# A change to a kernel

A Trainium2 kernel in Tile. Each change is traced through the code before it is run; then its result is given, and at the end why.

## The inputs

From the reference program:

~~~python
D_MODEL = 2048
BATCH = 1
SEQ = 256
DEPTH = 2
MIX_WIDTH = D_MODEL
DN_HEADS = 8
DN_HEAD_DIM = (MIX_WIDTH // 2) // DN_HEADS
DN_WIDTH = DN_HEADS * DN_HEAD_DIM
CONV_K = 4
CHUNK = 64
AT_HEAD_DIM = 64
AT_Q_HEADS = (MIX_WIDTH - DN_WIDTH) // AT_HEAD_DIM
AT_KV_HEADS = 2
AT_WIDTH = AT_Q_HEADS * AT_HEAD_DIM
AT_KV_WIDTH = AT_KV_HEADS * AT_HEAD_DIM
WINDOW = 128
ROPE_THETA = 10000.0
COL_SIZES = (3 * DN_WIDTH, DN_WIDTH, DN_HEADS, DN_HEADS, AT_WIDTH, AT_KV_WIDTH, AT_KV_WIDTH)
IN_COLS = 3 * DN_WIDTH + DN_WIDTH + 2 * DN_HEADS + AT_WIDTH + 2 * AT_KV_WIDTH
FFN_DIM = ((8 * D_MODEL + 3 * 256 - 1) // (3 * 256)) * 256
N_MOD = 6
EPS = 1e-6
kernel_name = "hybrid_deltanet_swa_sink_adaln_block"
_drawn_inputs = setup_inputs
def setup_inputs(seed: int = 0) -> dict:
    key = jax.random.key(seed)
    ks = jax.random.split(key, 20)
    f32 = jnp.float32
    nrm = lambda k, shp, s: jax.random.normal(k, shp, f32) * s
    return {
        "x": nrm(ks[0], (BATCH, SEQ, D_MODEL), 1.0),
        "c": nrm(ks[1], (BATCH, D_MODEL), 1.0),
        "ln_mix": 1.0 + nrm(ks[2], (DEPTH, D_MODEL), 0.02),
        "ln_ffn": 1.0 + nrm(ks[3], (DEPTH, D_MODEL), 0.02),
        "w_ada": nrm(ks[4], (DEPTH, D_MODEL, N_MOD * D_MODEL), D_MODEL ** -0.5),
        "b_ada": nrm(ks[5], (DEPTH, N_MOD * D_MODEL), 0.02),
        "w_in": nrm(ks[6], (DEPTH, D_MODEL, IN_COLS), D_MODEL ** -0.5),
        "dn_conv_w": nrm(ks[7], (DEPTH, CONV_K, 3 * DN_WIDTH), CONV_K ** -0.5),
        "dn_a_log": jnp.log(jax.random.uniform(ks[8], (DEPTH, DN_HEADS), f32, 1.0, 16.0)),
        "dn_dt_bias": jnp.log(jnp.expm1(jax.random.uniform(ks[9], (DEPTH, DN_HEADS), f32, 0.001, 0.1))),
        "dn_norm_w": 1.0 + nrm(ks[10], (DEPTH, DN_HEAD_DIM), 0.02),
        "attn_sinks": nrm(ks[11], (DEPTH, AT_Q_HEADS), 0.5),
        "w_out": nrm(ks[12], (DEPTH, MIX_WIDTH, D_MODEL), MIX_WIDTH ** -0.5),
        "w_gate_up": nrm(ks[13], (DEPTH, D_MODEL, 2 * FFN_DIM), D_MODEL ** -0.5),
        "w_down": nrm(ks[14], (DEPTH, FFN_DIM, D_MODEL), FFN_DIM ** -0.5),
        "ln_final": 1.0 + nrm(ks[15], (D_MODEL,), 0.02),
    }
def setup_inputs(seed=0):
    import zlib
    import numpy as np
    out = dict(_drawn_inputs(seed))
    spreads = {}
    factors = {'ln_mix': 3.748,
     'ln_ffn': 3.098,
     'dn_norm_w': 6.136,
     'attn_sinks': 42.515,
     'ln_final': 7.824}
    for name, (base, spread) in spreads.items():
        noise = np.random.default_rng([zlib.crc32(name.encode()), seed]).standard_normal(out[name].shape)
        drawn = base * np.exp(spread * noise) if base else spread * noise
        out[name] = __import__('jax').numpy.asarray(drawn.astype(out[name].dtype))
    for name, factor in factors.items():
        out[name] = (out[name] * factor).astype(out[name].dtype)
    return out
~~~

## The kernel

This version passes the check below. Parts that the changes do not touch are left out, as marked.

~~~python
import numpy as np
import concourse.bass as bass
import concourse.tile as tile
from concourse import mybir
F32 = mybir.dt.float32
F32R = mybir.dt.float32r
AF = mybir.ActivationFunctionType
ALU = mybir.AluOpType
PSUM = bass.MemoryType.PSUM
D, T, L, H, NH, FT = 2048, 256, 2, 8, 16, 44
KT = D // 128
NF, NB = 11, 4
EPS = 1e-6
LEVELS = (1, 2, 4, 8, 16, 32, 64)
NEG = -1e30
class Cols:
    def __init__(self):
        self.n, self.at = 0, {}
    def add(self, name, n):
        self.at[name] = (self.n, n)
        self.n += n
CONST = Cols()
for _n, _w in (("ident", 128), ("triX", 256), ("ls", 128), ("amask", 256), ("ev", 1), ("cos", 256), ("sin", 256)):
    CONST.add(_n, _w)
for _b in LEVELS:
    CONST.add(f"m{_b}", 128 // _b)
PAR = Cols()
PAR.add("ln_final", 16)
for _l in range(L):
    for _n, _w in (("ln_mix", 16), ("ln_ffn", 16), ("conv", 96), ("norm_w", 1), ("sink", 16), ("a_log", 8), ("dt", 8)):
        PAR.add(f"{_n}{_l}", _w)
def constants():
    p = np.arange(128)[:, None]
    j = np.arange(128)[None, :]
    out = {"ident": p == j, "triX": np.concatenate([j >= p, np.ones((128, 128))], 1), "ls": p > j}
    own = np.where(j <= p, 0.0, NEG)
    out["amask"] = np.concatenate([np.where(j > p, 0.0, NEG), own], 1)
    out["ev"] = -1.0 * (p % 2 == 0)
    inv = 10000.0 ** (-np.arange(32, dtype=np.float32) * np.float32(2.0) / np.float32(64))
    ang = np.arange(T, dtype=np.float32)[None, :] * inv.astype(np.float32)[np.arange(128) % 32][:, None]
    out["cos"] = np.cos(ang.astype(np.float64))
    out["sin"] = np.sin(ang.astype(np.float64)) * np.where(p % 64 < 32, -1.0, 1.0)
    for b in LEVELS:
        n = np.arange(128 // b)[None, :] % (64 // b)
        out[f"m{b}"] = -1.0 * ((p // (2 * b) == n) & ((p // b) % 2 == 1))
    return np.concatenate([np.asarray(out[k], np.float32) for k in CONST.at], 1)
class Build:
    def __init__(self, tc, sb, ps):
        self.tc, self.nc, self.sb, self.ps = tc, tc.nc, sb, ps
        self.k = 0
    def t(self, tag, shape, dt=F32, bufs=None):
        self.k += 1
        return self.sb.tile(shape, dt, tag=tag, name=f"{tag}_{self.k}", bufs=bufs)
    def big(self):
        self.k += 1
        return self.ps.tile([128, 512], F32, tag="pm", name=f"pm_{self.k}", bufs=3)
    def small(self):
        self.k += 1
        return self.ps.tile([128, 512], F32, tag="psm", name=f"psm_{self.k}", bufs=5)
P_, V_ = "P", "V"
class Steps:
    def __init__(self):
        self.live = []
    def add(self, gen, phase=V_, wait=1):
        item = [gen, phase, wait]
        self.live.append(item)
        return item
    def run(self, phase):
        for item in list(self.live):
# ... lines 70 to 76 left out
            except StopIteration:
                self.live.remove(item)
                continue
            item[1], item[2] = r if isinstance(r, tuple) else (r, 0)
    def tick(self, between=None):
        self.run(P_)
        if between:
            between()
        self.run(V_)
    def drain(self):
        while self.live:
            self.tick()
class Weights:
    AHEAD, SPLIT = 6, 2
    def __init__(self, b):
        self.b, self.units, self.got = b, [], {}
        self.loaded = self.used = 0
    def add(self, src, n):
        self.units.append((src, n))
    def load(self, upto):
        b = self.b
        while self.loaded < min(upto, len(self.units)):
            src, n = self.units[self.loaded]
            w = b.t("w", [128, 1024], bufs=4)
            b.nc.sync.dma_start(out=w[:, : n * 128], in_=src)
            self.got[self.loaded] = [w, []]
            self.loaded += 1
    def split(self, u, part):
        if u >= len(self.units):
            return
        self.load(u + 1)
        b, n = self.b, self.units[u][1]
        w, parts = self.got[u]
        if len(parts) > part:
            return
        lo, hi = 4 * part, min(n, 4 * part + 4)
        if hi <= lo:
            return
        wh = b.t("wh", [128, 4, 128], F32R, bufs=8)
        wl = b.t("wl", [128, 4, 128], F32R, bufs=8)
        wv = w[:, lo * 128 : hi * 128].rearrange("p (k c) -> p k c", c=128)
        b.nc.scalar.copy(out=wh[:, : hi - lo, :], in_=wv)
        b.nc.vector.tensor_tensor(
            out=wl[:, : hi - lo, :], in0=wv, in1=wh[:, : hi - lo, :].bitcast(F32), op=ALU.subtract
        )
        parts.append((wh, wl))
    def pair(self, u, k):
        wh, wl = self.got[u][1][k // 4]
        return wh[:, k % 4, :], wl[:, k % 4, :]
def trunk(tc, xT, bada, crow, par, con, w_in, w_ba, w_ada, w_out, w_gu, w_dn, out):
    nc = tc.nc
    with (
        tc.tile_pool(name="sb", bufs=1) as sb,
        tc.tile_pool(name="ps", bufs=1, space=PSUM) as ps,
        tc.manual_schedule(),
    ):
        b = Build(tc, sb, ps)
        S = Steps()
        pr = b.t("par", [128, PAR.n])
        cn = b.t("con", [128, CONST.n])
        x = b.t("x", [128, KT, T])
        cs = b.t("cs", [128, D])
        mod = b.t("mod", [128, L, 96])
        nc.sync.dma_start(out=cs, in_=crow)
        nc.sync.dma_start(out=mod, in_=bada)
        nc.sync.dma_start(out=pr, in_=par)
        nc.sync.dma_start(out=x[:, 0:8, :], in_=xT[:, 0:8, :])
        nc.sync.dma_start(out=x[:, 8:16, :], in_=xT[:, 8:16, :])
        nc.sync.dma_start(out=cn, in_=con)
        def P(name, lo=0, hi=None):
            a, n = PAR.at[name]
            return pr[:, a + lo : a + (n if hi is None else hi)]
        def C(name):
            a, n = CONST.at[name]
            return cn[:, a : a + n]
        ident, triX, ls = C("ident"), C("triX"), C("ls")
        tri, ones = triX[:, 0:128], triX[:, 128:256]
        one = ones[:, 0:1]
        half_c = b.t("halfc", [128, 2, 2])
        nc.vector.memset(half_c[:, 0, :], 0.5)
        nc.vector.memset(half_c[:, 1, :], -0.5)
        W = Weights(b)
        for l in range(L):
            for i in range(42):
                for u in range(2):
                    W.add(w_in[l, i][:, u * 1024 : u * 1024 + 1024], 8)
            for half in range(2):
                for c in range(KT):
                    W.add(w_out[l, half, c // 2][:, (c % 2) * 1024 : (c % 2) * 1024 + 1024], 8)
            for nb in range(NB):
                for f in range(NF):
                    for g in range(2):
                        for u in range(2):
                            W.add(w_gu[l, nb * NF + f, g][:, u * 1024 : u * 1024 + 1024], 8)
                for k in range(KT):
                    W.add(w_dn[l, nb, k][:, 0:768], 6)
                    W.add(w_dn[l, nb, k][:, 768:1408], 5)
        per_layer = len(W.units) // L
        for i in range(4):
            cv = cs[:, i * 512 : i * 512 + 512]
            th = b.t("kq", [128, 512], bufs=2)
            nc.scalar.activation(out=th, in_=cv, func=AF.Tanh, scale=0.5)
            nc.vector.tensor_scalar(out=th, in0=th, scalar1=0.5, scalar2=0.5, op0=ALU.mult, op1=ALU.add)
            nc.vector.tensor_tensor(out=cv, in0=th, in1=cv, op=ALU.mult)
        class Ada:
            def __init__(self):
                self.todo = [
                    (l, m, k, i) for l in range(L) for m in (1, 0, 2, 4, 3, 5) for k in range(KT) for i in range(2)
                ]
                self.pos = {it: n for n, it in enumerate(self.todo)}
                self.nload = self.ndone = 0
                self.tiles = {}
                e = lambda l, u: l * per_layer + u - 8
                self.due = [(64, 0), (160, e(0, 116)), (192, e(0, 160)), (352, e(1, 0)), (384, e(1, 160))]
            def want(self, u):
                lo_n, lo_u = self.due[0]
                for n, uu in self.due[1:]:
                    if u < uu:
                        return lo_n + int((n - lo_n) * (u - lo_u) / (uu - lo_u) + 0.999)
                    lo_n, lo_u = n, uu
                return lo_n
            def load(self, tag="wada", unit=0):
                l, m, k, i = self.todo[self.nload]
                w = b.t(tag, [128, 1024], bufs=4 if tag == "w" else 3)
                nc.sync.dma_start(out=w, in_=w_ada[l, m, k][:, i * 1024 : i * 1024 + 1024])
                self.tiles[self.nload] = (w, unit)
                self.nload += 1
            def compute(self, eng):
                l, m, k, i = self.todo[self.ndone]
                w, _ = self.tiles.pop(self.ndone)
                self.ndone += 1
                if i == 0:
                    self.part = b.t("n2", [128, 2], bufs=4)
                part = self.part
                ci, pi = cs[:, i * 1024 : i * 1024 + 1024], part[:, i : i + 1]
                if eng == "dve":
                    nc.vector.tensor_tensor_reduce(
                        out=w, in0=w, in1=ci, scale=1.0, scalar=0.0, op0=ALU.mult, op1=ALU.add, accum_out=pi
                    )
                else:
                    nc.gpsimd.tensor_tensor(out=w, in0=w, in1=ci, op=ALU.mult)
                    yield V_, 3
                    nc.scalar.activation(out=w, in_=w, func=AF.Copy, accum_out=pi)
                    yield V_, 1
                if i == 1:
                    at = m * 16 + k
                    nc.vector.scalar_tensor_tensor(
                        out=mod[:, l, at : at + 1], in0=part[:, 0:1], scalar=part[:, 1:2],
                        in1=mod[:, l, at : at + 1], op0=ALU.add, op1=ALU.add,
                    )
            def through(self, l, m):
                last = self.pos[l, m, KT - 1, 1]
                while self.ndone <= last:
                    if self.nload == self.ndone:
                        self.load()
                    for _ in self.compute("dve"):
                        pass
            def unit(self, u, t, ffn):
                if t == 0:
                    n = min(self.want(u + 3), len(self.todo))
                    while self.nload < n and self.nload - self.ndone < 3:
                        self.load(unit=u)
                elif t == 2 and self.nload > self.ndone and self.tiles[self.ndone][1] <= u - 2:
                    S.add(self.compute("dve" if ffn and (self.ndone // 2) % 2 else "pool"), wait=0)
        ada = Ada()
        phase = {"ffn": False}
        def M(l, m, lo=0, hi=16):
            return mod[:, l, m * 16 + lo : m * 16 + hi]
        def mm3(q, wp, a, first, last):
            wh, wl = wp
            nc.tensor.matmul(q, wh, a[:, 0, :], start=first, stop=False)
            nc.tensor.matmul(q, wh, a[:, 1, :], start=False, stop=False)
            nc.tensor.matmul(q, wl, a[:, 0, :], start=False, stop=last)
        def gemm(acts):
            q = b.big()[:, 0:T]
            n, done = len(acts), 0
            while done < n:
                u = W.used
                m = W.units[u][1]
                W.split(u, 0)
                W.split(u, 1)
                for t in range((m + 1) // 2):
                    ada.unit(u, t, phase["ffn"])
                    if t == 2:
                        W.load(u + W.AHEAD + 1)
                    S.tick((lambda: W.split(u + W.SPLIT, t // 2)) if t in (0, 2) else None)
                    for k in range(2 * t, min(m, 2 * t + 2)):
                        while acts[done + k] is None:
                            S.tick()
                        mm3(q, W.pair(u, k), acts[done + k], done + k == 0, done + k == n - 1)
                W.got.pop(u)
                W.used += 1
                done += m
            return q
        def gemm_pair(make):
            qs = [b.big()[:, 0:T] for _ in range(2)]
            u = W.used
            for k, a in enumerate(make()):
                for i in range(2):
                    mm3(qs[i], W.pair(u + 2 * i + k // 8, k % 8), a, k == 0, k == KT - 1)
                if k % 4 == 3:
                    W.split(u + 4 + k // 8, k // 4 % 2)
                    W.load(u + 4 + k // 4)
            for v in range(4):
                W.got.pop(u + v)
            W.used += 4
            W.load(W.used + W.AHEAD)
            return qs
        def act_tile():
            return b.t("act", [128, 2, T], F32R, bufs=31)
        def split_act(src, outs, at):
            a = act_tile()
            nc.scalar.copy(out=a[:, 0, :], in_=src)
            yield V_
            nc.vector.tensor_tensor(out=a[:, 1, :], in0=src, in1=a[:, 0, :].bitcast(F32), op=ALU.subtract)
            outs[at] = a
        def power(out, in_, which):
            nc.gpsimd.tensor_tensor(out=out, in0=in_, in1=half_c[:, which, :], op=ALU.pow)
        sums = {}
        def square_in(key, k):
            sq = b.t("th", [128, T], bufs=2)
            nc.scalar.activation(out=sq, in_=x[:, k, :], func=AF.Square)
            yield V_
            if k == 0:
                sums[key] = b.t("sacc", [128, T], bufs=1)
                nc.vector.tensor_copy(out=sums[key], in_=sq)
            else:
                nc.vector.tensor_tensor(out=sums[key], in0=sums[key], in1=sq, op=ALU.add)
        def rms(key):
            s = sums[key]
            q = b.small()
            for tb in range(2):
                nc.tensor.matmul(q[:, tb : tb + 1], s[:, tb * 128 : (tb + 1) * 128], one, start=True, stop=True)
            m = b.t("n2", [128, 2], bufs=4)
            nc.vector.tensor_scalar(out=m, in0=q[:, 0:2], scalar1=1.0 / D, scalar2=EPS, op0=ALU.mult, op1=ALU.add)
            r = b.t("n2r", [128, 2], bufs=2)
            power(r, m, 1)
            dg = b.t("do", [128, 2, 128], bufs=2)
            for tb in range(2):
                nc.vector.tensor_scalar(out=dg[:, tb, :], in0=ident, scalar1=r[:, tb : tb + 1], scalar2=None, op0=ALU.mult)
            q2 = b.small()
            nc.tensor.matmul(q2[:, 0:T], ones, dg.rearrange("p a c -> p (a c)"), start=True, stop=True)
            rb = b.t("ry", [128, T], bufs=2)
            nc.scalar.copy(out=rb, in_=q2[:, 0:T])
            return rb
        def normed(key, ln, l, sh, sc):
            S.drain()
            g = b.t("gain", [128, 16], bufs=2)
            nc.vector.scalar_tensor_tensor(out=g, in0=M(l, sc), scalar=1.0, in1=ln, op0=ALU.add, op1=ALU.mult)
            rb = rms(key)
            for v in range(4):
                for part in range(2):
                    W.split(W.used + v, part)
            hs = []
            def make():
                for k in range(KT):
                    y = b.t("th", [128, T], bufs=2)
                    nc.vector.scalar_tensor_tensor(
                        out=y, in0=x[:, k, :], scalar=g[:, k : k + 1], in1=rb, op0=ALU.mult, op1=ALU.mult
                    )
                    a = act_tile()
                    s1 = M(l, sh, k, k + 1)
                    nc.scalar.activation(out=a[:, 0, :], in_=y, func=AF.Identity, bias=s1)
                    nc.vector.scalar_tensor_tensor(
                        out=a[:, 1, :], in0=y, scalar=s1, in1=a[:, 0, :].bitcast(F32), op0=ALU.add, op1=ALU.subtract
                    )
                    hs.append(a)
                    yield a
            return hs, make
        def add_x(q, gt, k, key=None):
            nc.vector.scalar_tensor_tensor(
                out=x[:, k, :], in0=q, scalar=gt[:, k : k + 1], in1=x[:, k, :], op0=ALU.mult, op1=ALU.add
            )
            if key:
                yield V_
                yield from square_in(key, k)
        def betas(l, hs, got):
            w = b.t("cv", [128, 16, 16], bufs=4)
            nc.sync.dma_start(out=w, in_=w_ba[l])
            yield V_, 5
            ws = b.t("kq", [128, 16, 2, 16], F32R, bufs=2)
            nc.scalar.copy(out=ws[:, :, 0, :], in_=w)
            yield V_
            nc.vector.tensor_tensor(out=ws[:, :, 1, :], in0=w, in1=ws[:, :, 0, :].bitcast(F32), op=ALU.subtract)
            ba = b.t("ba", [128, 2, 16], bufs=1)
            for tb in range(2):
                yield P_
                q = b.small()
                for k in range(KT):
                    at = slice(tb * 128, (tb + 1) * 128)
                    nc.tensor.matmul(
                        q[:, 0:32], hs[k][:, 0, at], ws[:, k, :, :].rearrange("p a c -> p (a c)"), start=k == 0, stop=False
                    )
                    nc.tensor.matmul(q[:, 0:16], hs[k][:, 1, at], ws[:, k, 0, :], start=False, stop=k == KT - 1)
                yield V_
                lo = b.t("balo", [128, 16], bufs=1)
                nc.scalar.copy(out=lo, in_=q[:, 16:32])
                yield V_
                nc.vector.tensor_tensor(out=ba[:, tb, :], in0=q[:, 0:16], in1=lo, op=ALU.add)
            yield V_
            beta = b.t("beta", [128, 2, 8], bufs=2)
            nc.scalar.activation(out=beta, in_=ba[:, :, 0:8], func=AF.Tanh, scale=0.5)
            na = b.t("nega", [128, 8], bufs=1)
            nc.scalar.activation(out=na, in_=P(f"a_log{l}"), func=AF.Exp)
            v, u, s, s2, y = (b.t(n, [128, 2, 8], bufs=1) for n in ("sp_v", "sp_u", "sp_s", "sp_s2", "sp_y"))
            for tb in range(2):
                nc.vector.tensor_tensor(out=v[:, tb, :], in0=ba[:, tb, 8:16], in1=P(f"dt{l}"), op=ALU.add)
            nc.vector.scalar_tensor_tensor(out=u, in0=v, scalar=-1.0, in1=v, op0=ALU.mult, op1=ALU.max)
            yield V_
            nc.scalar.activation(out=u, in_=u, func=AF.Exp, scale=-1.0)
            nc.vector.tensor_scalar(out=beta, in0=beta, scalar1=0.5, scalar2=0.5, op0=ALU.mult, op1=ALU.add)
            nc.vector.tensor_scalar(out=na, in0=na, scalar1=-1.0, scalar2=None, op0=ALU.mult)
            yield V_
            nc.vector.tensor_scalar(out=s, in0=u, scalar1=2.0, scalar2=None, op0=ALU.add)
            nc.vector.reciprocal(out=s, in_=s)
            nc.vector.tensor_tensor(out=s, in0=s, in1=u, op=ALU.mult)
            nc.vector.tensor_tensor(out=s2, in0=s, in1=s, op=ALU.mult)
            nc.vector.tensor_scalar(out=y, in0=s2, scalar1=2.0 / 15, scalar2=2.0 / 13, op0=ALU.mult, op1=ALU.add)
            for n in (11, 9, 7, 5, 3, 1):
                nc.vector.tensor_tensor(out=y, in0=y, in1=s2, op=ALU.mult)
                nc.vector.tensor_scalar(out=y, in0=y, scalar1=2.0 / n, scalar2=None, op0=ALU.add)
                if n in (9, 5):
                    yield V_
            nc.vector.tensor_tensor(out=y, in0=y, in1=s, op=ALU.mult)
            g = b.t("g", [128, 2, 8], bufs=2)
            nc.vector.scalar_tensor_tensor(out=g, in0=v, scalar=0.0, in1=y, op0=ALU.max, op1=ALU.add)
            for tb in range(2):
                nc.vector.tensor_tensor(out=g[:, tb, :], in0=g[:, tb, :], in1=na, op=ALU.mult)
            got += [beta, g]
        def rope(q, res):
            xs = b.t("cv", [128, T], bufs=4)
            y = b.t("ry", [128, T], bufs=2)
            for i in range(4):
                nc.scalar.copy(out=xs[i * 32 : i * 32 + 32, :], in_=q[(i ^ 1) * 32 : (i ^ 1) * 32 + 32, :])
                if i == 1:
                    yield V_
            yield V_, 1
            nc.vector.tensor_tensor(out=y, in0=q, in1=C("cos"), op=ALU.mult)
            nc.gpsimd.tensor_tensor(out=xs, in0=xs, in1=C("sin"), op=ALU.mult)
            yield V_, 1
            nc.vector.tensor_tensor(out=y, in0=y, in1=xs, op=ALU.add)
            res.append(y)
        def kv_heads(l, qk, qv, got):
            vT = b.t("cv", [128, T], bufs=4)
            nc.scalar.copy(out=vT, in_=qv)
            res = []
            yield from rope(qk, res)
            k = res[0]
            yield P_
            v = b.t("av", [128, 2, 128], bufs=1)
            q = b.small()
            for tb in range(2):
                nc.tensor.transpose(q[:, tb * 128 : tb * 128 + 128], vT[:, tb * 128 : tb * 128 + 128], ident)
            yield V_
            kks = []
            for n in range(2):
                kk = b.t("ak", [128, T], bufs=2)
                for hh in range(2):
                    nc.scalar.copy(out=kk[hh * 64 : hh * 64 + 64, :], in_=k[n * 64 : n * 64 + 64, :])
                kks.append(kk)
            nc.vector.tensor_copy(out=v.rearrange("p a c -> p (a c)"), in_=q[:, 0:256])
            ns = b.t("nsink", [128, 16], bufs=2)
            nc.vector.tensor_scalar(out=ns, in0=P(f"sink{l}"), scalar1=-1.0, scalar2=None, op0=ALU.mult)
            got += kks + [v, ns]
        SPANS = ((0, 0, 128), (1, 128, 384))
        def attention(l, j, q, kv, outs):
            res = []
            yield from rope(q, res)
            while len(kv) < 4 or (j and outs[j - 1] is None):
                yield P_
            yield P_, 1
            q = res[0]
            kk, v, ns = kv[j // 4], kv[2], kv[3]
            vh = v[:, :, (j // 4) * 64 : (j // 4) * 64 + 64]
            rd = b.t("ard", [128, 2, 2], bufs=2)
            ss, sms = [b.small() for _ in range(2)], []
            for lo, hi, k0, k1 in ((0, 128, 0, 128), (128, 384, 0, 256)):
                for hh in range(2):
# ... lines 455 to 457 left out
            for hh in range(2):
# ... lines 459 to 462 left out
                for tb, lo, hi in SPANS:
                    ma = C("amask")[:, 128:256] if tb == 0 else C("amask")
                    nc.vector.tensor_tensor_reduce(
                        out=sm[:, lo:hi], in0=s[:, lo:hi], in1=ma, scale=1.0, scalar=-3e38,
# ... lines 467 to 522 left out
        def twice_silu(out, y):
            th = b.t("th", [128, T], bufs=2)
            nc.scalar.activation(out=th, in_=y, func=AF.Tanh, scale=0.5)
            yield V_
            nc.vector.scalar_tensor_tensor(out=out, in0=th, scalar=1.0, in1=y, op0=ALU.add, op1=ALU.mult)
        def conv_silu(l, out, q, ct, st, name):
            cw = P(f"conv{l}", ct * 4, ct * 4 + 4)
            y = b.t("cv", [128, T], bufs=4)
            nc.scalar.activation(out=y, in_=q, func=AF.Copy, scale=cw[:, 3:4])
            yield V_
            for d in (1, 2, 3):
                nc.vector.scalar_tensor_tensor(
                    out=y[:, d:], in0=q[:, : T - d], scalar=cw[:, 3 - d : 4 - d], in1=y[:, d:], op0=ALU.mult, op1=ALU.add
                )
                if d == 2:
                    yield V_
            yield V_
            yield from twice_silu(out, y)
            st[name] = out
        def gate(q, st):
            z = b.t("z", [128, T], bufs=2)
            yield from twice_silu(z, q)
            st["z"] = z
        def pairs(ap, s):
            return ap.rearrange("p (m two b) -> p m two b", two=2, b=s)
        ytl = {}
# ... lines 549 to 551 left out
        def delta(l, h, st, outs):
# ... lines 553 to 564 left out
            E = b.t("w3", [128, 384], bufs=5)
# ... lines 566 to 595 left out
            B = b.t("B", [128, 2, 384], bufs=2)
# ... lines 597 to 605 left out
            MT = B[:, 0, :]
            U = b.t("U", [128, 256], bufs=2)
# ... lines 608 to 611 left out
            for s in LEVELS:
                yield P_, 1
                Y = ytl[s]
# ... lines 615 to 676 left out
                if s == 8:
                    V = b.t("V", [128, 2, 128], bufs=2)
                    for tb in range(2):
                        nc.scalar.activation(
                            out=V[:, tb, :], in_=qv[:, tb * 128 : tb * 128 + 128], func=AF.Copy,
                            scale=rk[:, tb : tb + 1],
                        )
                    sq = b.t("cv", [128, T], bufs=4)
                    nc.scalar.activation(out=sq, in_=kq[:, 1, :], func=AF.Square)
                if s == 16:
                    qn = b.t("qn", [128, 2], bufs=2)
# ... lines 688 to 691 left out
            yield P_, 1
            q1 = b.small()
            nc.tensor.matmul(q1[:, 0:128], U[:, 0:128], V[:, 0, :], start=True, stop=True)
            yield V_
            nc.scalar.copy(out=y[:, 0, :], in_=q1[:, 0:128])
            yield P_, 1
            q1 = b.small()
            nc.tensor.matmul(q1[:, 0:128], MT[:, 128:256], y[:, 0, :], start=True, stop=True)
            yield V_
            nc.vector.tensor_tensor(out=V[:, 1, :], in0=V[:, 1, :], in1=q1[:, 0:128], op=ALU.subtract)
            yield P_, 1
            q2 = b.small()
            nc.tensor.matmul(q2[:, 0:128], U[:, 128:256], V[:, 1, :], start=True, stop=True)
            yield V_
            nc.scalar.copy(out=y[:, 1, :], in_=q2[:, 0:128])
            yield P_, 1
            I = B[:, 1, :]
            qo = b.small()
            nc.tensor.matmul(qo[:, 0:128], I[:, 0:128], y[:, 0, :], start=True, stop=True)
            nc.tensor.matmul(qo[:, 128:256], I[:, 128:256], y[:, 0, :], start=True, stop=False)
# ... lines 712 to 714 left out
            for tb in range(2):
                junk = b.t("junk", [128, 128], bufs=2)
                nc.scalar.activation(
                    out=junk, in_=qo[:, tb * 128 : tb * 128 + 128], func=AF.Square, accum_out=so[:, tb : tb + 1]
                )
            yield V_
# ... lines 721 to 725 left out
            for tb in range(2):
                nc.scalar.activation(
                    out=o[:, tb, :], in_=qo[:, tb * 128 : tb * 128 + 128], func=AF.Copy, scale=f[:, tb : tb + 1]
                )
            yield P_, 1
            while "z" not in st or (h == H - 1 and "end" not in st):
                yield P_
            qt = b.small()
            for tb in range(2):
                nc.tensor.transpose(qt[:, tb * 128 : tb * 128 + 128], o[:, tb, :], ident)
            yield V_
            y2 = b.t("dn", [128, T], bufs=2)
            nc.vector.scalar_tensor_tensor(
                out=y2, in0=qt[:, 0:T], scalar=nw[l], in1=st["z"], op0=ALU.mult, op1=ALU.mult
            )
            yield V_
            yield from split_act(y2, outs, h)
        def swiglu(qg, qu, mids, f):
            sg = b.t("th", [128, T], bufs=2)
            nc.scalar.activation(out=sg, in_=qg, func=AF.Silu)
            yield V_
            md = b.t("dn", [128, T], bufs=2)
            nc.vector.tensor_tensor(out=md, in0=qu, in1=sg, op=ALU.mult)
            yield V_
            yield from split_act(md, mids, f)
        nw = []
        for l in range(L):
            t_ = b.t(f"nw{l}", [128, 1])
            nc.vector.tensor_scalar(out=t_, in0=P(f"norm_w{l}"), scalar1=0.5, scalar2=None, op0=ALU.mult)
            nw.append(t_)
        for n in range(6):
            ada.load("wada" if n % 2 else "w")
        for k in range(KT):
            for _ in square_in("m0", k):
                pass
        for n in range(64):
            for _ in ada.compute("dve"):
                pass
            if ada.nload < 64:
                ada.load("wada" if ada.nload % 2 else "w")
        W.load(4)
        for l in range(L):
            phase["ffn"] = False
            ada.through(l, 0)
            hs, make = normed(f"m{l}", P(f"ln_mix{l}"), l, 0, 1)
            qk, qv = gemm_pair(make)
            kv, bgs = [], []
            S.add(kv_heads(l, qk, qv, kv))
            S.add(betas(l, hs, bgs))
            at_out, dn_out = [None] * 8, [None] * 8
            for h in range(H):
                S.add(attention(l, h, gemm(hs), kv, at_out))
                while h > 1 and dn_out[h - 2] is None:
                    S.tick()
                kq = b.t("kq", [128, 2, T], bufs=2)
                st = {"kq": kq, "bg": bgs}
                S.add(conv_silu(l, kq[:, 0, :], gemm(hs), 8 + h, st, "k"))
                S.add(delta(l, h, st, dn_out))
                S.add(conv_silu(l, kq[:, 1, :], gemm(hs), h, st, "q"))
                vT = b.t("cv", [128, T], bufs=4)
                S.add(conv_silu(l, vT, gemm(hs), 16 + h, st, "v"))
                S.add(gate(gemm(hs), st))
            st["end"] = True
            ada.through(l, 2)
            for k in range(KT):
                S.add(add_x(gemm(at_out), M(l, 2), k))
            for k in range(KT):
                S.add(add_x(gemm(dn_out), M(l, 2), k, f"f{l}"))
            ada.through(l, 3)
            hs, make = normed(f"f{l}", P(f"ln_ffn{l}"), l, 3, 4)
            phase["ffn"] = True
            for nb in range(NB):
                mids = [None] * NF
                for f in range(NF):
                    qs = gemm_pair(make) if nb == f == 0 else [gemm(hs) for _ in range(2)]
                    S.add(swiglu(*qs, mids, f))
                if nb == 0:
                    ada.through(l, 5)
                for k in range(KT):
                    S.add(add_x(gemm(mids), M(l, 5), k, f"m{l + 1}" if nb == NB - 1 else None))
        S.drain()
        rb = rms(f"m{L}")
        for k in range(KT):
            y = b.t("th", [128, T], bufs=2)
            nc.vector.scalar_tensor_tensor(
                out=y, in0=x[:, k, :], scalar=P("ln_final", k, k + 1), in1=rb, op0=ALU.mult, op1=ALU.mult
            )
            nc.sync.dma_start(out=out[k], in_=y)
def kernel(**inputs):
    import concourse.bacc as bacc
    from concourse.bass_utils import run_bass_kernel_spmd
    a = {k: np.asarray(v) for k, v in inputs.items()}
    cc = np.ascontiguousarray
    def col(v):
        return v.reshape(-1, 128).T
    def row(v):
        return np.broadcast_to(v[None, :], (128, v.size))
    pars = {"ln_final": col(a["ln_final"])}
    for l in range(L):
        pars[f"ln_mix{l}"] = col(a["ln_mix"][l])
        pars[f"ln_ffn{l}"] = col(a["ln_ffn"][l])
        pars[f"conv{l}"] = a["dn_conv_w"][l].reshape(4, 24, 128).transpose(2, 1, 0).reshape(128, 96)
        pars[f"norm_w{l}"] = a["dn_norm_w"][l][:, None]
        pars[f"sink{l}"] = row(a["attn_sinks"][l])
        pars[f"a_log{l}"] = row(a["dn_a_log"][l])
        pars[f"dt{l}"] = row(a["dn_dt_bias"][l])
    order = [5136, 5264]
    for h in range(H):
        order += [4112 + 128 * h, 1024 + 128 * h, 128 * h, 2048 + 128 * h, 3072 + 128 * h]
    w_in = a["w_in"].reshape(L, KT, 128, -1)
    ins = {
        "xT": cc(a["x"][0].T.reshape(KT, 128, T).transpose(1, 0, 2)),
        "bada": cc(a["b_ada"].reshape(L, 96, 128).transpose(2, 0, 1)),
        "crow": cc(row(a["c"][0])),
        "par": cc(np.concatenate([pars[k] for k in PAR.at], 1)),
        "con": constants(),
        "w_in": cc(np.stack([w_in[..., c : c + 128] for c in order], 1).transpose(0, 1, 3, 2, 4)).reshape(L, 42, 128, 2048),
        "w_ba": cc(w_in[..., 4096:4112].transpose(0, 2, 1, 3)),
        "w_ada": cc(a["w_ada"].reshape(L, D, 6, KT, 128).transpose(0, 2, 3, 4, 1)),
        "w_out": cc(
            a["w_out"].reshape(L, 2, 8, 128, 8, 2, 128)[:, ::-1].transpose(0, 1, 4, 3, 5, 2, 6)
        ).reshape(L, 2, 8, 128, 2048),
        "w_gu": cc(a["w_gate_up"].reshape(L, KT, 128, 2, FT, 128).transpose(0, 4, 3, 2, 1, 5)).reshape(L, FT, 2, 128, 2048),
        "w_dn": cc(a["w_down"].reshape(L, NB, NF, 128, KT, 128).transpose(0, 1, 4, 3, 2, 5)).reshape(
            L, NB, KT, 128, NF * 128
        ),
    }
    nc = bacc.Bacc("TRN2", target_bir_lowering=False, num_devices=1)
    args = [nc.dram_tensor(n, v.shape, mybir.dt.from_np(v.dtype), kind="ExternalInput").ap() for n, v in ins.items()]
    args.append(nc.dram_tensor("out", (KT, 128, T), F32, kind="ExternalOutput").ap())
    with tile.TileContext(nc) as tc:
        trunk(tc, *args)
    r = run_bass_kernel_spmd(nc, [ins], core_ids=[0])
    y = np.asarray(r.results[0]["out"]).reshape(D, T)
    return cc(y.T)[None]
~~~

## The check

Each version is built for the chip and then run in the instruction-level simulator with its race detector on. The run must end, and the outputs must be finite and agree with the reference within bounds. A version can fail by a data race, a semaphore race, a deadlock, NaN or inf, wrong values, a read of memory that it has not written, or a refusal by the build. The simulator fills memory that was never written with NaN and refuses most reads of bytes that still belong to an earlier tile. Tile gives a tile its slot at its first write; tiles of one tag take their slots in the order in which the code first writes them, while other ready work may be reordered; a deadlock over slots is found when the kernel is built.

## Change 1, to the kernel above

~~~diff
--- before.py
+++ after.py
@@ -93,6 +93,14 @@
         self.loaded = self.used = 0
     def add(self, src, n):
         self.units.append((src, n))
+    def tile(self, src):
+        for u in range(2):
+            self.add(src[:, u * 1024 : u * 1024 + 1024], 8)
+    def quad(self, srcs):
+        srcs = list(srcs)
+        for u in range(2):
+            for src in srcs:
+                self.add(src[:, u * 1024 : u * 1024 + 1024], 8)
     def load(self, upto):
         b = self.b
         while self.loaded < min(upto, len(self.units)):
@@ -157,17 +165,17 @@
         nc.vector.memset(half_c[:, 1, :], -0.5)
         W = Weights(b)
         for l in range(L):
-            for i in range(42):
-                for u in range(2):
-                    W.add(w_in[l, i][:, u * 1024 : u * 1024 + 1024], 8)
+            W.quad(w_in[l, i] for i in range(4))
+            for i in range(4, 42):
+                W.tile(w_in[l, i])
             for half in range(2):
                 for c in range(KT):
                     W.add(w_out[l, half, c // 2][:, (c % 2) * 1024 : (c % 2) * 1024 + 1024], 8)
+            W.quad(w_gu[l, f, g] for f in range(2) for g in range(2))
             for nb in range(NB):
-                for f in range(NF):
+                for f in range(2 if nb == 0 else 0, NF):
                     for g in range(2):
-                        for u in range(2):
-                            W.add(w_gu[l, nb * NF + f, g][:, u * 1024 : u * 1024 + 1024], 8)
+                        W.tile(w_gu[l, nb * NF + f, g])
                 for k in range(KT):
                     W.add(w_dn[l, nb, k][:, 0:768], 6)
                     W.add(w_dn[l, nb, k][:, 768:1408], 5)
@@ -187,7 +195,9 @@
                 self.nload = self.ndone = 0
                 self.tiles = {}
                 e = lambda l, u: l * per_layer + u - 8
-                self.due = [(64, 0), (160, e(0, 116)), (192, e(0, 160)), (352, e(1, 0)), (384, e(1, 160))]
+                self.due = [
+                    (64, 0), (160, e(0, 116)), (192, e(0, 160)), (304, e(1, 0)), (352, e(1, 116)), (384, e(1, 160))
+                ]
             def want(self, u):
                 lo_n, lo_u = self.due[0]
                 for n, uu in self.due[1:]:
@@ -268,20 +278,26 @@
                 W.used += 1
                 done += m
             return q
-        def gemm_pair(make):
-            qs = [b.big()[:, 0:T] for _ in range(2)]
+        def gemm_quad(make):
+            qs = [b.big() if i < 2 else b.small() for i in range(4)]
             u = W.used
             for k, a in enumerate(make()):
-                for i in range(2):
-                    mm3(qs[i], W.pair(u + 2 * i + k // 8, k % 8), a, k == 0, k == KT - 1)
-                if k % 4 == 3:
-                    W.split(u + 4 + k // 8, k // 4 % 2)
-                    W.load(u + 4 + k // 4)
-            for v in range(4):
-                W.got.pop(u + v)
-            W.used += 4
+                for i in range(4):
+                    v = u + 4 * (k // 8) + i
+                    W.split(v, k % 8 // 4)
+                    mm3(qs[i][:, 0:T], W.pair(v, k % 8), a, k == 0, k == KT - 1)
+                    if k % 4 == 3 and k < KT - 1:
+                        W.split(v + 4 * (k // 4 % 2), (k // 4 + 1) % 2)
+                if k == 4:
+                    W.load(u + 8)
+                if k % 8 == 7:
+                    for i in range(4):
+                        W.got.pop(u + 4 * (k // 8) + i)
+                if k > 8 and k % 2:
+                    W.load(u + 8 + (k - 7) // 2)
+            W.used += 8
             W.load(W.used + W.AHEAD)
-            return qs
+            return [q[:, 0:T] for q in qs]
         def act_tile():
             return b.t("act", [128, 2, T], F32R, bufs=31)
         def split_act(src, outs, at):
@@ -312,8 +328,10 @@
             r = b.t("n2r", [128, 2], bufs=2)
             power(r, m, 1)
             dg = b.t("do", [128, 2, 128], bufs=2)
-            for tb in range(2):
-                nc.vector.tensor_scalar(out=dg[:, tb, :], in0=ident, scalar1=r[:, tb : tb + 1], scalar2=None, op0=ALU.mult)
+            nc.vector.tensor_tensor(
+                out=dg, in0=ident.unsqueeze(1).to_broadcast([128, 2, 128]),
+                in1=r.unsqueeze(2).to_broadcast([128, 2, 128]), op=ALU.mult,
+            )
             q2 = b.small()
             nc.tensor.matmul(q2[:, 0:T], ones, dg.rearrange("p a c -> p (a c)"), start=True, stop=True)
             rb = b.t("ry", [128, T], bufs=2)
@@ -323,22 +341,27 @@
             S.drain()
             g = b.t("gain", [128, 16], bufs=2)
             nc.vector.scalar_tensor_tensor(out=g, in0=M(l, sc), scalar=1.0, in1=ln, op0=ALU.add, op1=ALU.mult)
+            for v in (2, 3):
+                W.split(W.used + v, 0)
             rb = rms(key)
-            for v in range(4):
-                for part in range(2):
-                    W.split(W.used + v, part)
             hs = []
             def make():
-                for k in range(KT):
-                    y = b.t("th", [128, T], bufs=2)
+                ys = []
+                def scaled(k):
+                    y = b.t("cv", [128, T], bufs=4)
                     nc.vector.scalar_tensor_tensor(
                         out=y, in0=x[:, k, :], scalar=g[:, k : k + 1], in1=rb, op0=ALU.mult, op1=ALU.mult
                     )
+                    ys.append(y)
+                scaled(0)
+                for k in range(KT):
+                    if k < KT - 1:
+                        scaled(k + 1)
                     a = act_tile()
                     s1 = M(l, sh, k, k + 1)
-                    nc.scalar.activation(out=a[:, 0, :], in_=y, func=AF.Identity, bias=s1)
+                    nc.scalar.activation(out=a[:, 0, :], in_=ys[k], func=AF.Identity, bias=s1)
                     nc.vector.scalar_tensor_tensor(
-                        out=a[:, 1, :], in0=y, scalar=s1, in1=a[:, 0, :].bitcast(F32), op0=ALU.add, op1=ALU.subtract
+                        out=a[:, 1, :], in0=ys[k], scalar=s1, in1=a[:, 0, :].bitcast(F32), op0=ALU.add, op1=ALU.subtract
                     )
                     hs.append(a)
                     yield a
@@ -350,10 +373,10 @@
             if key:
                 yield V_
                 yield from square_in(key, k)
-        def betas(l, hs, got):
-            w = b.t("cv", [128, 16, 16], bufs=4)
-            nc.sync.dma_start(out=w, in_=w_ba[l])
-            yield V_, 5
+            if key == f"m{L}":
+                yield V_
+                nc.scalar.activation(out=x[:, k, :], in_=x[:, k, :], func=AF.Copy, scale=P("ln_final", k, k + 1))
+        def betas(l, hs, w, got):
             ws = b.t("kq", [128, 16, 2, 16], F32R, bufs=2)
             nc.scalar.copy(out=ws[:, :, 0, :], in_=w)
             yield V_
@@ -768,18 +791,20 @@
             phase["ffn"] = False
             ada.through(l, 0)
             hs, make = normed(f"m{l}", P(f"ln_mix{l}"), l, 0, 1)
-            qk, qv = gemm_pair(make)
+            wba = b.t("cv", [128, 16, 16], bufs=4)
+            nc.sync.dma_start(out=wba, in_=w_ba[l])
+            qk, qv, qq, qk0 = gemm_quad(make)
             kv, bgs = [], []
             S.add(kv_heads(l, qk, qv, kv))
-            S.add(betas(l, hs, bgs))
+            S.add(betas(l, hs, wba, bgs))
             at_out, dn_out = [None] * 8, [None] * 8
             for h in range(H):
-                S.add(attention(l, h, gemm(hs), kv, at_out))
+                S.add(attention(l, h, gemm(hs) if h else qq, kv, at_out))
                 while h > 1 and dn_out[h - 2] is None:
                     S.tick()
                 kq = b.t("kq", [128, 2, T], bufs=2)
                 st = {"kq": kq, "bg": bgs}
-                S.add(conv_silu(l, kq[:, 0, :], gemm(hs), 8 + h, st, "k"))
+                S.add(conv_silu(l, kq[:, 0, :], gemm(hs) if h else qk0, 8 + h, st, "k"))
                 S.add(delta(l, h, st, dn_out))
                 S.add(conv_silu(l, kq[:, 1, :], gemm(hs), h, st, "q"))
                 vT = b.t("cv", [128, T], bufs=4)
@@ -796,21 +821,22 @@
             phase["ffn"] = True
             for nb in range(NB):
                 mids = [None] * NF
-                for f in range(NF):
-                    qs = gemm_pair(make) if nb == f == 0 else [gemm(hs) for _ in range(2)]
-                    S.add(swiglu(*qs, mids, f))
+                if nb == 0:
+                    qs = gemm_quad(make)
+                    for f in range(2):
+                        S.add(swiglu(*qs[2 * f : 2 * f + 2], mids, f))
+                for f in range(0 if nb else 2, NF):
+                    S.add(swiglu(gemm(hs), gemm(hs), mids, f))
                 if nb == 0:
                     ada.through(l, 5)
                 for k in range(KT):
                     S.add(add_x(gemm(mids), M(l, 5), k, f"m{l + 1}" if nb == NB - 1 else None))
         S.drain()
-        rb = rms(f"m{L}")
-        for k in range(KT):
-            y = b.t("th", [128, T], bufs=2)
-            nc.vector.scalar_tensor_tensor(
-                out=y, in0=x[:, k, :], scalar=P("ln_final", k, k + 1), in1=rb, op0=ALU.mult, op1=ALU.mult
-            )
-            nc.sync.dma_start(out=out[k], in_=y)
+        rb = rms(f"m{L}").unsqueeze(1).to_broadcast([128, 2, T])
+        for i, k in enumerate(range(0, KT, 2)):
+            eng = nc.gpsimd if i in (2, 5) else nc.vector
+            eng.tensor_tensor(out=x[:, k : k + 2, :], in0=x[:, k : k + 2, :], in1=rb, op=ALU.mult)
+            nc.sync.dma_start(out=out[:, k : k + 2, :], in_=x[:, k : k + 2, :])
 def kernel(**inputs):
     import concourse.bacc as bacc
     from concourse.bass_utils import run_bass_kernel_spmd
@@ -852,9 +878,9 @@
     }
     nc = bacc.Bacc("TRN2", target_bir_lowering=False, num_devices=1)
     args = [nc.dram_tensor(n, v.shape, mybir.dt.from_np(v.dtype), kind="ExternalInput").ap() for n, v in ins.items()]
-    args.append(nc.dram_tensor("out", (KT, 128, T), F32, kind="ExternalOutput").ap())
+    args.append(nc.dram_tensor("out", (128, KT, T), F32, kind="ExternalOutput").ap())
     with tile.TileContext(nc) as tc:
         trunk(tc, *args)
     r = run_bass_kernel_spmd(nc, [ins], core_ids=[0])
-    y = np.asarray(r.results[0]["out"]).reshape(D, T)
+    y = np.asarray(r.results[0]["out"]).transpose(1, 0, 2).reshape(D, T)
     return cc(y.T)[None]
~~~

### Trace

1. The diff in order.
- `Weights.tile`/`quad`: unit order only; `quad` emits four sources' first halves, then their second halves.
- Unit list: `w_in` 0..3 and the first four `w_gu` tiles use `quad`.
- `ada.due`: load pacing.
- `gemm_quad`: two `pm` banks and two `psm` banks, 8 units; tags `w` (4), `wh`/`wl` (8).
- `rms`: one broadcast multiply into `do`.
- `normed`: fewer early splits; y tiles move from `th` (2) to `cv` (4).
- `add_x`: scales x by `ln_final` for key `m2`. `betas`: `w` becomes an argument; the DMA and `yield V_, 5` go.
- Layer body: `wba` (`cv`) is loaded before `gemm_quad`; head 0 attention and k convolution take `qq`, `qk0`.
- FFN: the quad serves f=0,1. Tail: x scaled in place, stored in 8 pieces, `out` (128, KT, T).

2. Unit order. With u the base, `v = u + 4 * (k // 8) + i` names source i's half k//8, as `quad` emits it. `order` begins 5136 (k), 5264 (v), 4112 (attention 0), 1024 (k of head 0), matching `qk, qv, qq, qk0`. The `w_gu` sequence is (f0,g0),(f0,g1),(f1,g0),(f1,g1), and `qs[2 * f : 2 * f + 2]` takes gate and up. The remaining nb=0 tiles start at f=2 in both lists. Correct.

3. Splits in the quad. In the first quad `normed` makes part 0 of units 2 and 3; k=0 makes 0 and 1. k=3 makes part 1 of units 0..3: 8 `wh` live. k=7 makes part 0 of units 4..7; the part 0 slots of units 0..3 had their last matmul at k=3. k=11 makes part 1 of units 4..7; k=15 makes none. `pair` always finds its part, and the pops at k=7 and k=15 follow the last use.

4. Raw `w` slots. At k=4 `W.load(u + 8)` reuses slots whose both parts were split by k=3. At k=9 `W.load(u + 9)` asks for a fifth raw tile while units 4..7 await their k=11 splits. Is that a cycle? The DMA blocks only the sync queue, and the k=11 splits need only loads already issued. It closes. The old `gemm` does likewise: `W.load(u + W.AHEAD + 1)` precedes the split of unit u+2 part 1. A slot may thus wait for a release written later, provided the engine queues do not close a loop.

5. PSUM. Quad outputs take 2 `pm` and 2 `psm` banks, one group per bank, so no `start` clears another group's bits (the Trainium skill's PSUM page: `first_mm` clears bits over the whole bank on the quadrants written). After the quad `qq` and `qk0` hold two of five `psm`; betas adds one at a time. `qk0` ends at tap d=3, and `qq` at the cosine multiply. Attention's two banks come only after `len(kv) == 4`. From the printed users no bank shortage shows.

6. `rms`: ident viewed [128,2,128] times r as [128,2,128] gives `dg[p,tb,c] = ident[p,c]*r[p,tb]`, the old values. Both inputs are SBUF, outputs match in shape.

7. `cv` during the quad. `wba` takes a slot at its DMA. Only y_k and y_{k+1} are live at once, 3 of 4 slots. Would `wba` block a strict rotation at y_3? The FFN answers: 16 `hs` tiles stay live while 44 `mids` pass through 31 `act` slots, impossible by rotation, so slots come from a free pool. This closes.

8. `cv` after the quad. Before the first following `gemm`, `S.add` has queued kv_heads, betas, attention(0), conv_silu k and delta(0), with no tick between. The head of `run` is left out; `wait=1` is read as one skipped V phase, equal for all of these. On tick 2's V phase, in order:
- kv_heads: `nc.scalar.copy(out=vT, in_=qv)`, `cv`; then rope's `xs`, `cv`.
- betas: `nc.scalar.copy(out=ws[:, :, 0, :], in_=w)`, reading `wba`, still `cv`.
- attention: rope's second `xs`, `cv`.
- conv_silu: `nc.scalar.activation(out=y, in_=q, ...)`, `cv`.
Live: wba, vT, xs, xs, y = five tiles, four slots. Formerly attention's gemm gave 8 ticks before its rope and 8 more before conv k, so the kv tiles and betas' `w` were finished.

9. Which release can serve y? 
- vT: its PE transposes come after the rope, about tick 8.
- Each `xs`: ScalarE copies i=2,3 come in tick 3, behind y in ScalarE's order; gpsimd and VectorE use follows.
- wba: its last reader is betas' VectorE subtract in tick 3, which needs only the already issued `ws` copy.
So `wba` is the only candidate. Is its subtract reachable while ScalarE waits at y?

10. Tick 3 is t=2 of the first gemm. `S.tick(... if t in (0, 2) ...)` calls `between` before V, so `W.split(u + 2, 1)` is written first: ScalarE copies `wh`, then VectorE subtracts into `wl`. Unit u+2 has no part 1 yet, so this split is real. Betas' subtract stands behind the `wl` subtract on VectorE. The loop is: ScalarE y waits for `wba`'s release; that is betas' subtract; it is behind `wl`'s subtract on VectorE; that waits for the `wh` copy on ScalarE; that is behind y. In written engine order it closes. ScalarE and VectorE queues are strict FIFO by the Trainium skill's PSUM page.

11. Could the builder lift betas' subtract ahead? Ready work may in general be reordered, and then `wba` would be freed. The kernel runs under `tc.manual_schedule()`, and the hand interleaving by ticks indicates that written order is kept; that reading is not proved by a printed line.

12. Remaining places.
- `ry` after the quad: kv rope and attention rope, 2 of 2; `rb`'s last reader was in `make`.
- `add_x` for `m2`: Square reads x, then after a V step x is scaled in place, so the sum has unscaled x. The value x·ln_final·rb is the old one.
- Tail: `S.drain()` precedes `rms`; each pair is multiplied once and stored; gpsimd operands are SBUF. `transpose(1, 0, 2)` matches (128, KT, T).
- `ada.due`: 304 units before layer 1 exceeds the 256 needed for m=1,0 there, and `through` covers any shortfall.
- The FFN quad followed by two swiglu: two `th`, two `dn`, no `cv`.

13. Weighing. The weights, arithmetic and store close by steps 2, 3 and 12. The one fault found is the fifth live `cv` tile in steps 8 to 10, met in layer 0 before any output exists. If written order holds per engine, the build should find a slot deadlock. If ready work may pass, the version would probably run. The forecast is deadlock, with that reservation.

Verdict before the run: it deadlocks (chance of passing: 34 in 100).

### Result

The version deadlocked.

~~~text
DeadlockException: Deadlock detected!
Tile w_222_799 (needed by I-800, InstDMACopy from kernel.py::109) is waiting for a slot of tag 'w' of pool 'sb' (bufs=4); all of that tag's slots are held by w_211_725, w_216_761, w_220_795, w_221_797.
Tile cv_240_839 (needed by I-840, InstActivation from kernel.py::554) is waiting for a slot of tag 'cv' of pool 'sb' (bufs=4); all of that tag's slots are held by cv_148_447, cv_234_827, cv_235_829, cv_238_835.
If the tiles on a line above must be live at the same time, raise bufs= for their tag or give some of them another tag.
  line 882, in kernel: with tile.TileContext(nc) as tc:
~~~

## Trying a fix

Steps 8 to 10 found it. `cv_240_839`, for I-840, is the convolution's `y`; `cv_148_447` is `wba`; `cv_234_827`, `cv_235_829` and `cv_238_835` are `vT` and the two `xs`. `w_222_799` waits downstream. `wba` needs a slot outside `cv`; `kq` has one idle.

~~~diff
--- before.py
+++ after.py
@@ -792,5 +792,5 @@
             ada.through(l, 0)
             hs, make = normed(f"m{l}", P(f"ln_mix{l}"), l, 0, 1)
-            wba = b.t("cv", [128, 16, 16], bufs=4)
+            wba = b.t("kq", [128, 16, 16], bufs=2)
             nc.sync.dma_start(out=wba, in_=w_ba[l])
             qk, qv, qq, qk0 = gemm_quad(make)
~~~

`vT`, two `xs` and `y` then fill exactly four `cv` slots. `wba` and `ws` fill both `kq` slots; head 0 first writes its `kq` in tick 6, after the tick 3 subtract has read `wba`, in VectorE order. Head 1 needs `ws` released, as before. The allocation does not grow. The risks are a left-out user of either tag, or a later fault that the deadlock hid. Passing is likely. Chance of passing: 82 in 100.

The patched version passed the check.

The run confirms the cause and the forecast: with `wba` in `kq`, both lines of the message are gone and the check passes; nothing was run on a chip. The patch cures the fault for the check. The quad, its order and `bufs=4` stay. Given up is only a spare `kq` slot: head 0's write of `kq` now needs `wba` released. The tick numbers rest on the left-out head of `run`.

## Why change 1 failed

The deciding rule, from the code and the message, is that a tag cannot serve five live tiles from four slots when each possible release is written behind the fifth tile's writer, directly or through another engine, and written order is kept per engine. Before the change, attention 0's and the k convolution's gemms each put eight ticks between these users of `cv`, so the earlier tiles were released before the later ones were written.

On a chip. The build stops while the instructions are being ordered, so no program exists and nothing reaches a chip.

The trace in hindsight. The forecast was right; steps 8, 9 and 10 decide the case, and they hold. Step 8 rested on the left-out head of `run` for the meaning of `wait=1`; the holders' names fit its order. Step 11 left open whether the betas subtract could be lifted ahead under `tc.manual_schedule()`; the result shows that it was not. Step 4 found no cycle of the `w` loads' own in the quad, and the patched version, which leaves those loads alone, bears that out. The trace did not foresee `w_222` being reported alongside `cv`.

To carry over. When a change removes work, such as a gemm, that stood between queued generators under a manual schedule, count the live tiles of each shared tag in the phases where the generators now meet. For each holder, check whether its last reader is written behind the new tile's writer, directly or through another engine. The slots deadlock only if this is so for every holder; one release that does not depend on the writer is enough.
